# A change to a kernel

A Trainium2 kernel in raw Bass. Each change is traced through the code before it is run; then its result is given, and at the end why.

## The inputs

From the reference program:

~~~python
D_MODEL = 2048
BATCH = 1
SEQ = 256
DEPTH = 2
HEAD_DIM = 128
D_MIX = D_MODEL
N_HEADS_A = 10
N_HEADS_B = 6
N_HEADS_C = 8
N_HEADS_D = 8
IDX_HEADS = 16
IDX_DIM = 64
TOPK_MAX = 256
DILATED = ((128, 1), (512, 4), (2048, 16))
BLOCK = 128
ROPE_THETA = 10000.0
EPS = 1e-6
A_Q = N_HEADS_A * HEAD_DIM
IDX_Q = IDX_HEADS * IDX_DIM
B_W = N_HEADS_B * HEAD_DIM
C_W = N_HEADS_C * HEAD_DIM
D_W = N_HEADS_D * HEAD_DIM
SPLIT0 = (A_Q, HEAD_DIM, HEAD_DIM, IDX_Q, IDX_DIM, IDX_HEADS, B_W, B_W, B_W, D_MIX)
SPLIT1 = (C_W, C_W, C_W, D_W, D_W, D_W, N_HEADS_D, D_MIX)
IN0 = sum(SPLIT0)
IN1 = sum(SPLIT1)
F32 = jnp.float32
DEPTH_2 = 1
MIX_WIDTH = D_MODEL
NSA_HEADS = 8
NSA_KV_HEADS = 2
HEAD_DIM_2 = MIX_WIDTH // 2 // NSA_HEADS
NSA_WIDTH = NSA_HEADS * HEAD_DIM_2
GQA_GROUP = NSA_HEADS // NSA_KV_HEADS
KV_WIDTH = NSA_KV_HEADS * HEAD_DIM_2
ROPE_DIM = HEAD_DIM_2 // 4
ROPE_THETA_2 = 500000.0
CMP_LEN = 32
CMP_STRIDE = 16
CMP_HIDDEN = 2 * HEAD_DIM_2
SEL_LEN = 64
N_GATES = 3
def setup_inputs(seed=0):
    out = dict(first_inputs(seed))
    for name, value in second_inputs(seed + 1).items():
        if name != "x":
            out[name + "_2"] = value
    return out
def setup_inputs(seed=0):
    import zlib
    import numpy as np
    out = dict(_drawn_inputs(seed))
    spreads = {}
    factors = {'norm0': 3.512,
     'norm1': 4.839,
     'ff1_pre_g_2': 4.094,
     'ff1_post_g_2': 5.879,
     'mix_pre_g_2': 3.349,
     'mix_post_g_2': 13.265,
     'cmp_pos_k_2': 6.599,
     'nsa_gate_b_2': 46.309,
     'rg_b_a_2': 54.633,
     'rg_b_i_2': 40.988,
     'attn_out_g_2': 26.37,
     'rec_out_g_2': 26.669,
     'ff2_pre_g_2': 22.841,
     'ff2_post_g_2': 36.728,
     'ple_pre_g_2': 34.367,
     'ple_post_g_2': 25.248,
     'cmp_pos_v_2': 5.906,
     'conv_b_2': 4.946}
    for name, (base, spread) in spreads.items():
        noise = np.random.default_rng([zlib.crc32(name.encode()), seed]).standard_normal(out[name].shape)
        drawn = base * np.exp(spread * noise) if base else spread * noise
        out[name] = __import__('jax').numpy.asarray(drawn.astype(out[name].dtype))
    for name, factor in factors.items():
        out[name] = (out[name] * factor).astype(out[name].dtype)
    return out
~~~

## The kernel

This version passes the check below. Parts that the changes do not touch are left out, as marked.

~~~python
from contextlib import ExitStack
import numpy as np
import concourse.bass as bass
from concourse import mybir
F32 = mybir.dt.float32
F32R = mybir.dt.float32r
I32 = mybir.dt.int32
ACT = mybir.ActivationFunctionType
ALU = mybir.AluOpType
AX_X = mybir.AxisListType.X
P = 128
SEQ = 256
NT = SEQ // P
D = 2048
KC = D // P
BW = 512
UC = 4
UNIT = UC * BW
RAW = 4
PARTS = 2
DFF = 5632
FB = DFF // BW
# ... lines 23 to 65 left out
def build(nc, t):
    blocks = []
    def plan(w, c0, widths, chunks=KC):
        first = len(blocks)
        for width in widths:
            u = blocks[-1][0] + len(blocks[-1][4]) if blocks else 0
            blocks.append((u, w, c0, width, [(k, min(UC, chunks - k)) for k in range(0, chunks, UC)]))
            c0 += width
        return first
    def plan_other(units):
        blocks.append((blocks[-1][0] + len(blocks[-1][4]), None, 0, 0, [None] * units))
        return len(blocks) - 1
    L0_QKV = plan(t["w_in0"], 0, [BW] * 9 + [G0 - 9 * BW])
    L0_GATE = plan(t["w_in0"], G0, [BW] * 4)
    L0_OUT = plan(t["w_out0"], 0, [BW] * 4)
    L1_QKV = plan(t["w_in1"], 0, [BW] * 12)
    L1_GATE = plan(t["w_in1"], FL, [BW] * 3 + [260, 260])
    L1_OUT = plan(t["w_out1"], 0, [BW] * 4)
    FF1 = plan_other(12 * FB)
    MIX_REC = plan(t["w_in_2"], ZG, [BW] * 3 + [268, 268])
    MIX_QKV = plan(t["w_in_2"], 0, [BW] * 5)
    CMP = plan_other(4)
    plan_other(4)
    MIX_OUT = plan(t["w_out_2"], 0, [BW] * 4)
    FF2 = plan_other(12 * FB)
    PLE_GATE = plan(t["w_ple_gate_2"], 0, [BW] * 4)
    PLE_PROJ = plan(t["w_ple_proj_2"], 0, [BW] * 4, 2)
    N_UNITS = blocks[-1][0] + 1
    first_unit = [b[0] for b in blocks]
    pair_of, drains_before, drains = {}, {}, [0, 0]
    for b in range(len(blocks)):
        if b not in (FF1, FF2):
            pair_of[b] = sum(drains) % 2
            drains_before[b] = drains[pair_of[b]]
            drains[pair_of[b]] += 1
    block_of = {}
    for b, blk in enumerate(blocks):
        for n in range(len(blk[4])):
            block_of[blk[0] + n] = (b, n)
    turned_before, gained_before, n_turned, n_gained = {}, {}, 0, 0
    for name, steps, normed in (("n0", 8, True), ("y0", 8, False), ("n1", 8, True), ("y1", 8, False),
                                ("ff1", 8, True), ("h1", 2 * FB, False), ("mix", 8, True), ("attn", 4, True),
                                ("ff2", 8, True), ("h2", 2 * FB, False), ("ple", 8, True), ("p", 2, False)):
        turned_before[name], gained_before[name] = n_turned, n_gained
        n_turned += steps
        n_gained += steps if normed else 0
    with ExitStack() as ctx:
        def sb(name, shape, dt=F32):
            return ctx.enter_context(nc.sbuf_tensor(name, shape, dt))
# ... lines 115 to 123 stand in the diff
        ones = sb("ones", [P, P])
        causal = sb("causal", [P, 3 * P])
        other_mask = sb("other_mask", [P, 3 * P])
        upto = sb("upto", [P, NT, SEQ])
        rope128 = sb("rope128", [P, 2, NT, 64])
        rope64 = sb("rope64", [P, 2, NT, 32])
# ... lines 130 to 136 stand in the diff
        scaled = sb("scaled", [P, 2, BW])
        gained = sb("gained", [P, 2, UC, P])
        h_hi = sb("h_hi", [P, UC, SEQ], F32R)
        h_lo = sb("h_lo", [P, UC, SEQ], F32R)
        ps = ctx.enter_context(nc.psum_tensor("ps", [P, 8, BW], F32))
        z0 = z[:, 0:2 * W0].rearrange("p (t n) -> p t n", t=NT)
        z1 = z[:, 0:2 * W1].rearrange("p (t n) -> p t n", t=NT)
        z2 = z[:, 0:2 * W2].rearrange("p (t n) -> p t n", t=NT)
        rot_a, rot_b = z[:, 13984:14752], z[:, 14752:15520]
        ik_twice = z[:, 15520:15776].rearrange("p (t n) -> p t n", t=NT)
        grow = z[:, 12288:14336]
        out2 = z[:, 2048:6144].rearrange("p (t n) -> p t n", t=NT)
        silu = z[:, 0:1024].rearrange("p (t n) -> p t n", t=NT)
        hid = z[:, 1024:2048].rearrange("p (t n) -> p t n", t=NT)
        ple_gate = z[:, 6144:10240].rearrange("p (t n) -> p t n", t=NT)
        p_in = z[:, 10240:10752].rearrange("p (t n) -> p t n", t=NT)
        qkT = work[:, 0:1024].rearrange("p (b n) -> p b n", b=2)
        neg = work[:, 1024:1792].rearrange("p (b n) -> p b n", b=2)
        prob = work[:, 1792:2560].rearrange("p (b n) -> p b n", b=2)
        probT = work[:, 2560:2944]
        rest_a = work[:, 2944:3456]
        rest_b = work[:, 3456:3840]
        GAIN = {"n0": 0, "n1": 16, "ff1": 32, "mix": 48, "attn": 64, "rec": 72, "ff2": 80, "ple": 96}
        CONV, CONVB, BA, BI, LAM, INV, POSK, POSV = 112, 144, 152, 160, 168, 176, 192, 224
        m4sp = st[:, 0:8]
        ssq, root, rstd, half_rstd, half_square = (st[:, o:o + 2] for o in (8, 10, 12, 14, 28))
        output_rstd, first_rstd, next_factor, next_mean = (st[:, o:o + 2] for o in (30, 178, 180, 182))
        post_ssq, next_ssq, small = (st[:, o:o + 8].rearrange("p (t j) -> p t j", t=NT) for o in (336, 344, 184))
        ff_weighted = z[:, 6144:10240].rearrange("p (t n) -> p t n", t=NT)
        last_weighted = [z[:, o:o + 2 * BW].rearrange("p (t n) -> p t n", t=NT) for o in (0, 1024, 10752, 14336)]
        low = st[:, 16:20].rearrange("p (b n) -> p b n", b=2)
        total = st[:, 20:24].rearrange("p (b n) -> p b n", b=2)
        inv = st[:, 24:26]
        share = st[:, 26:28]
        neg_log_f = st[:, 32:48].rearrange("p (t h) -> p t h", t=NT)
        forget_b, gate_bias = st[:, 48:56], st[:, 56:80]
        nsa_gates = st[:, 80:128].rearrange("p (t h) -> p t h", t=NT)
        best8 = st[:, 128:144].rearrange("p (t n) -> p t n", t=NT)
        idx_w = st[:, 144:176].rearrange("p (t n) -> p t n", t=NT)
# ... lines 176 to 198 left out
        raw_landed = [sem(f"raw_landed_{j}") for j in range(RAW)]
        hi_ready = sem("hi_ready")
        parts_ready = sem("parts_ready")
        parts_used = sem("parts_used")
# ... lines 203 to 235 left out
        for b in range(len(blocks)):
            if b < L0_GATE or L1_QKV <= b < L1_GATE or MIX_REC <= b < CMP:
                drain_kind[b] = "copy"
            elif MIX_OUT <= b < FF2:
                drain_kind[b] = "output"
            elif b < L0_OUT or L1_GATE <= b < L1_OUT:
                gate_no[b] = len(gate_no) + 1
                drain_kind[b] = "gate"
            elif b < L1_QKV or L1_OUT <= b < FF1:
                drain_kind[b] = "residual"
            elif CMP <= b < MIX_OUT:
                drain_kind[b] = "gelu"
            elif PLE_GATE <= b < PLE_PROJ:
                drain_kind[b] = "tanh"
            elif b >= PLE_PROJ:
                drain_kind[b] = "gated"
        def place_of(b):
            _, _, c0, width, _ = blocks[b]
            if b < L0_OUT:
                return z0[:, :, c0:c0 + width]
            if L1_QKV <= b < L1_OUT:
                return z1[:, :, c0:c0 + width]
            if MIX_REC <= b < CMP:
                return z2[:, :, c0:c0 + width]
            if MIX_OUT <= b < FF2 or b >= PLE_PROJ:
                return out2[:, :, c0:c0 + width]
            if b >= PLE_GATE:
                return ple_gate[:, :, c0:c0 + width]
            return res[:, :, c0:c0 + width]
        def added_before(no):
            return no * (4 * FB + 1) + 1
        def summed(b):
            return ps[:, 2 * pair_of[b]:2 * pair_of[b] + 2, 0:blocks[b][3]]
        def each(eng, count, body):
            pairs = count // 2
            if pairs >= 3:
                with eng.Fori(0, pairs) as i:
                    for r in range(2):
                        body(i * 2 + r, i, r)
            else:
                for n in range(2 * pairs):
                    body(n, n // 2, n % 2)
            for n in range(2 * pairs, count):
                body(n, n // 2, n % 2)
        def unit_size(u):
            return 2 * BW if isinstance(u, int) and u >= first_unit[PLE_PROJ] else UNIT
        def drained_before(b, pair):
            return sum(1 for x in pair_of if x < b and pair_of[x] == pair)
        def all_drained(eng, b):
            for pair in range(2):
                eng.wait_ge(drained[pair], drained_before(b, pair))
        jobs = []
        for h in range(10):
            jobs.append((z0, QA + h * HD, KA, VA, "sparse"))
        for h in range(6):
            jobs.append((z0, QB + h * HD, KB + h * HD, VB + h * HD, "dilated"))
        for h in range(8):
            jobs.append((z1, QC + h * HD, KCC + h * HD, VC + h * HD, "stick"))
        for h in range(8):
            jobs.append((z1, QD + h * HD, KD + h * HD, VD + h * HD, "forget"))
        for h in range(8):
            jobs.append((z2, ZQ + h * HD, ZKS + h // 4 * HD, ZVS + h // 4 * HD, "selected"))
            jobs.append((z2, ZQ + h * HD, ZKW + h // 4 * HD, ZVW + h // 4 * HD, "window"))
        beside = [1, 0] * 8 + [3] + [4] * 3 + [3] * 4 + [2] * 7 + [1] + [0] * 16
        def lagging(advance):
            held = [0]
            def before(n):
                if beside[n]:
                    advance(held[0])
            def after(n):
                if beside[n]:
                    advance(beside[n] - 1)
                else:
                    advance(held[0])
                held[0] = 1 if beside[n] else 0
            def flush():
                advance(held[0])
            return before, after, flush
        keys_of = (slice(0, P), slice(P, 3 * P))
        @block.sync
# ... lines 316 to 322 stand in the diff
            def load_block(b):
                u, w, c0, width, units = blocks[b]
                for g, (k0, n) in enumerate(units):
                    if b == L0_QKV:
                        if g == 0:
                            sp.dma_start(ident[:], t["ident"]).then_inc(first_landed, 16)
                            sp.dma_start(cols[:], t["cols"]).then_inc(first_landed, 16)
                        c = slice(g * BW, (g + 1) * BW)
                        sp.dma_start(res[:, :, c], t["x"][:, :, c]).then_inc(x_landed[g], 16)
                    j = (u + g) % RAW
                    load(u + g, j, slot(j, n, width),
                         w[k0 * P:(k0 + n) * P, c0:c0 + width].rearrange("(k p) n -> p k n", p=P), u < RAW)
            def load_run(b, count):
                u, w, c0, width, units = blocks[b]
                def body(n, i, r):
                    for j, (k0, m) in enumerate(units):
                        load(n * 4 + (u + j), j, slot(j, m, width),
                             w[k0 * P:(k0 + m) * P, bass.ds(n * BW + c0, BW)].rearrange("(k p) n -> p k n", p=P))
                each(sp, count, body)
            def load_ff(b, gate, up, down, then):
                u0 = first_unit[b]
                def gate_up(u, i):
                    for m, w in enumerate((gate, up)):
                        for j in range(4):
                            load(u + (4 * m + j), j, slot(j, UC, BW),
                                 w[j * BW:(j + 1) * BW, bass.ds(i * BW, BW)].rearrange("(k p) n -> p k n", p=P))
                def down4(u, i):
                    for j in range(4):
                        load(u + j, j, slot(j, UC, BW),
                             down[bass.ds(i * BW, BW), j * BW:(j + 1) * BW].rearrange("(k p) n -> p k n", p=P))
                gate_up(u0, 0)
                then()
                with sp.Fori(0, FB - 1) as i:
                    gate_up(i * 12 + (u0 + 8), i + 1)
                    down4(i * 12 + (u0 + 16), i)
                down4(u0 + 12 * FB - 4, FB - 1)
            def load_gain(row):
                sp.dma_start(grow, t["rows"][row:row + 1, :].to_broadcast([P, D])).then_inc(grow_landed, 16)
            load_block(L0_QKV)
# ... lines 362 to 367 left out
            sp.wait_ge(group_gated, 4)
            sp.dma_start(other_mask[:], t["strict"]).then_inc(strict_landed, 16)
# ... lines 370 to 372 left out
            for b in range(4):
                load_block(L1_OUT + b)
                if b == 0:
                    sp.wait_ge(group_gated, 8)
                    load_gain(0)
            def ff1_gain():
                sp.wait_ge(res_gained, 4)
                load_gain(1)
            load_ff(FF1, t["ff1_w_gate"], t["ff1_w_up"], t["ff1_w_down"], ff1_gain)
            for b in range(5):
                load_block(MIX_REC + b)
            sp.wait_ge(st_done, turned_before["mix"] + 8)
            for m, name in enumerate(("rg_w_a", "rg_w_i")):
                sp.dma_start(rg[:, m], t[name].rearrange("b i j -> i b j")).then_inc(mix_landed, 16)
            for m, name in enumerate(("cmp_k_w2", "cmp_v_w2")):
                sp.dma_start(cmp_w2[:, m], t[name].rearrange("(k p) n -> p k n", p=P)).then_inc(mix_landed, 16)
            for b in range(5):
                load_block(MIX_QKV + b)
            for m, name in enumerate(("cmp_k_w1", "cmp_v_w1")):
                for j in range(4):
                    load(first_unit[CMP] + 4 * m + j, j, raw[:, j, :].rearrange("p (l n) -> p l n", l=8),
                         t[name][j * 1024:(j + 1) * 1024, :].rearrange("(l p) n -> p l n", p=P))
            for b in range(4):
                load_block(MIX_OUT + b)
                if b == 0:
                    sp.wait_ge(st_scaled, 4)
                    load_gain(2)
            def ff2_gain():
                all_drained(sp, FF2)
                load_gain(3)
                sp.dma_start(p_in, t["p"]).then_inc(p_landed, 16)
            load_ff(FF2, t["ff2_w_gate"], t["ff2_w_up"], t["ff2_w_down"], ff2_gain)
            for b in range(4):
                load_block(PLE_GATE + b)
            sp.wait_ge(grow_used, 2)
            load_gain(4)
            for b in range(4):
                load_block(PLE_PROJ + b)
            for g in range(4):
                sp.wait_ge(res_updated, 24 + 2 * g + 2)
                c = slice(g * BW, (g + 1) * BW)
                sp.dma_start(t["out"][:, :, c], res[:, :, c]).then_inc(out_landed, 16)
            sp.wait_ge(out_landed, 64)
        CONSTANTS = (("causal", causal), ("dilated", other_mask), ("upto", upto),
                     ("rope128", rope128), ("rope64", rope64), ("cmp_ok", cmp_ok),
                     ("positions", position))
        @block.gpsimd
        def _(pool):
            for name, tile in CONSTANTS:
                shape = tile[:]
                if name in ("upto",):
                    shape = shape.rearrange("p t n -> p (t n)")
                if name.startswith("rope"):
                    shape = shape.rearrange("p c t n -> p (c t n)")
                pool.dma_start(shape, t[name]).then_inc(const_landed, 16)
            pool.dma_start(forget_b, t["b_f1"].to_broadcast([P, 8])).then_inc(const_landed, 16)
            pool.dma_start(gate_bias, t["nsa_gate_b"].to_broadcast([P, 24])).then_inc(const_landed, 16)
            nc.gpsimd.memset(ones[:], 1.0).then_inc(made["const_made"], 1)
            pool.wait_ge(group_gated, 8)
            nc.gpsimd.memset(out2, 0.0).then_inc(added, 1)
            pool.wait_ge(made["rec_out_squared"], 1)
            nc.gpsimd.memset(work[:, 0:2048], 0.0).then_inc(made["cmp_cleared"], 1)
            pool.wait_ge(res_updated, 16)
            nc.gpsimd.memset(out2, 0.0).then_inc(added, 1)
        ALL_CONST = 16 * (len(CONSTANTS) + 2)
        @block.tensor
        def _(pe):
# ... lines 440 to 447 stand in the diff
                        s = slice(tt * P, (tt + 1) * P)
                        nc.tensor.matmul(o, x[0][:, k0 + c, s], hi[:, c, 0:width], start=first and c == 0, stop=False)
                        nc.tensor.matmul(o, x[0][:, k0 + c, s], lo[:, c, 0:width], start=False, stop=False)
                        m = nc.tensor.matmul(o, x[1][:, k0 + c, s], hi[:, c, 0:width], start=False,
                                             stop=last and c == n - 1)
                m.then_inc(parts_used, 1)
            def advance(n, x=(x_hi, x_lo)):
                for _ in range(n):
                    u = at[0]
                    b, place = block_of[u]
                    _, _, _, width, units = blocks[b]
                    if place == 0 and drains_before[b]:
                        pe.wait_ge(drained[pair_of[b]], drains_before[b])
                    unit(u, u % RAW, *units[place], width, 2 * pair_of[b], place == 0, place == len(units) - 1, x)
                    at[0] += 1
            def run(b, count):
                u, _, _, width, units = blocks[b]
                def body(n, i, r):
                    pair = pair_of[b + r]
                    pe.wait_ge(drained[pair], i + drains_before[b + r])
                    for j, (k0, m) in enumerate(units):
                        unit(n * 4 + (u + j), j, k0, m, width, 2 * pair, j == 0, j == len(units) - 1)
                each(pe, count, body)
                at[0] = u + 4 * count
            def turn(name, s, chunks, r=None):
                r = s % 2 if r is None else r
                k = s + turned_before[name]
                if not isinstance(k, int) or k >= 2:
                    pe.wait_ge(st_done, k - 1)
                for c, chunk in enumerate(chunks):
                    m = nc.tensor.transpose(ps[:, 6 + r, c * P:(c + 1) * P], chunk, ident[:])
                m.then_inc(st_turned, 1)
            def turn_group(name, g, src, ready):
                for tt in range(NT):
                    ready(2 * g + tt)
                    turn(name, 2 * g + tt, [src(tt, g * UC + c) for c in range(UC)])
            def staged(name, g, groups=4):
                pe.wait_ge(st_done, turned_before[name] + 2 * min(g + 1, groups))
            def first_block(name, src, ready, next_unit, groups=4):
# ... lines 487 to 623 left out
            def first_gate_unit(b):
                def unit_of(g):
                    if g == 0:
                        pe.wait_ge(drained[1], drained_before(b, 1))
                    u = first_unit[b] + g
                    unit(u, u % RAW, g * UC, UC, BW, 2, g == 0, g == 3)
                return unit_of
            def feed_forward(b, no, hname):
                u0 = first_unit[b]
                h0 = no * FB
                a0 = added_before(no)
                def product(u, bank):
                    for j in range(4):
                        unit(u + j, j, j * UC, UC, BW, bank, j == 0, j == 3)
                def turn_hidden(i):
                    pe.wait_ge(hid_ready, i + (h0 + 1))
                    pe.wait_ge(added, i * 4 + a0)
                    for s in range(2):
                        turn(hname, i * 2 + s, [hid[:, s, c * P:(c + 1) * P] for c in range(UC)], s)
                def down(u, i):
                    pe.wait_ge(st_done, i * 2 + (turned_before[hname] + 2))
                    for j in range(4):
                        if j >= 2:
                            pe.wait_ge(added, i * 4 + (a0 + j - 1))
                        unit(u + j, j, 0, UC, BW, 4 + 2 * (j % 2), True, True, (h_hi, h_lo))
# ... lines 649 to 659 left out
            last_and_first_block("ff1", of_res, lambda s: pe.wait_ge(res_gained, s // 2 + 1), first_gate_unit(FF1))
            feed_forward(FF1, 0, "h1")
# ... lines 662 to 670 left out
                        i = nc.tensor.transpose(ps[:, 4 + b // 2, (b % 2) * SEQ + tt * P:(b % 2) * SEQ + (tt + 1) * P],
                                                z2[:, tt, c0 + b * P:c0 + (b + 1) * P], ident[:])
                return i
            turn_channels(ZX).then_inc(made["rec_x_turned"], 1)
            advance(2)
            pe.wait_ge(made["rec_padded"], 1)
            turn_channels(ZY).then_inc(made["rec_y_turned"], 1)
            advance(4)
            pe.wait_ge(made["rec_y_gelu"], 1)
            pe.wait_ge(made["rec_conv"], 1)
            pe.wait_ge(mix_landed, 64)
            for m, (done, free) in enumerate((("rec_r_product", None), ("rec_i_product", "rec_r_tanh"))):
                if free:
                    pe.wait_ge(made[free], 1)
                for b in range(LB):
                    i = nc.tensor.matmul(ps[:, 4 + b // 2, (b % 2) * SEQ:(b % 2 + 1) * SEQ], rg[:, m, b, :],
                                         by_block(r1)[:, b, :], start=True, stop=True)
                i.then_inc(made[done], 1)
                advance(2)
            advance(4)
            pe.wait_ge(made["rec_out_squared"], 1)
            for b in range(LB):
                i = nc.tensor.matmul(ps[:, 4, 0:SEQ], ones[:], by_block(r2)[:, b, :], start=b == 0, stop=b == LB - 1)
            i.then_inc(made["rec_summed"], 1)
            advance(2)
            pe.wait_ge(rotated, 3)
            pe.wait_ge(made["rec_norm_root"], 1)
            for m, c0 in enumerate((ZKC, ZVC)):
                for g in range(2):
                    for tt in range(NT):
                        i = nc.tensor.transpose(ps[:, 4 + m, g * SEQ + tt * P:g * SEQ + (tt + 1) * P],
                                                z2[:, tt, c0 + g * HD:c0 + (g + 1) * HD], ident[:])
                i.then_inc(made["cmp_turned"], 1)
            advance(2)
            xf = [x[:].rearrange("p k s -> p (k s)") for x in (x_hi, x_lo)]
            for m in range(2):
                b = CMP + m
                pe.wait_ge(made["cmp_lo"], m + 1)
                pe.wait_ge(drained[pair_of[b]], drains_before[b])
# ... lines 710 to 716 stand in the diff
                        nc.tensor.matmul(o, xf[0][:, c:c + 32], hi[:, l, :], start=j + l == 0, stop=False)
                        nc.tensor.matmul(o, xf[0][:, c:c + 32], lo[:, l, :], start=False, stop=False)
                        i = nc.tensor.matmul(o, xf[1][:, c:c + 32], hi[:, l, :], start=False, stop=j == 3 and l == 7)
                    i.then_inc(parts_used, 1)
            at[0] = first_unit[MIX_OUT]
            for m in range(2):
                pe.wait_ge(drained[pair_of[CMP + m]], drains_before[CMP + m] + 1)
                for k in range(2):
                    i = nc.tensor.transpose(ps[:, 6, 64 * m + 32 * k:64 * m + 32 * k + 32],
                                            cmp_hid[m][:, k * P:(k + 1) * P], ident[0:32, 0:32])
            i.then_inc(made["cmp_hid_turned"], 1)
            pe.wait_ge(made["cmp_hidT_ready"], 1)
            for k in range(2):
                nc.tensor.matmul(ps[:, 7, 0:32], cmp_w2[:, 0, k, :], cmp_hidT[0][:, 32 * k:32 * k + 32],
                                 start=k == 0, stop=k == 1)
            for g in range(2):
                for k in range(2):
                    i = nc.tensor.matmul(ps[0:NCMP, 7, P * (g + 1):P * (g + 2)],
                                         cmp_hidT[1][:, 32 * k + 16 * g:32 * k + 16 * g + NCMP], cmp_w2[:, 1, k, :],
                                         start=k == 0, stop=k == 1)
            i.then_inc(made["cmp_kv_made"], 1)
            pe.wait_ge(made["cmp_kv_ready"], 1)
            pe.wait_ge(rotated, 4)
            heads(32, 48)
            pe.wait_ge(made["cmp_weighted"], 1)
            pe.wait_ge(out_written, 48)
            for h in range(8):
                if h:
                    pe.wait_ge(made["cmp_p_copied"], h)
                for tt in range(NT):
                    c = 240 + (2 * h + tt) * NCMP
                    i = nc.tensor.transpose(ps[0:NCMP, 5, tt * P:(tt + 1) * P], rest_a[:, c:c + NCMP], ident[:])
                i.then_inc(made["cmp_p_turned"], 1)
                pe.wait_ge(made["cmp_p_copied"], h + 1)
                if h:
                    pe.wait_ge(made["cmp_added"], h)
                for tt in range(NT):
                    i = nc.tensor.matmul(ps[:, 6, tt * HD:(tt + 1) * HD], probT[0:NCMP, tt * P:(tt + 1) * P],
                                         cmp_v[0:NCMP, h // 4, :], start=True, stop=True)
                i.then_inc(made["cmp_mixed"], 1)
            pe.wait_ge(y_ready, 1)
            pe.wait_ge(made["rec_lo"], 1)
            first_block("attn", lambda tt, c: scaled[:, tt, c % UC * P:(c % UC + 1) * P],
                        lambda s: pe.wait_ge(st_scaled, s + 1), next_in_plan, 2)
            advance(12)
            first_block("ff2", of_res, updated(1), first_gate_unit(FF2))
            feed_forward(FF2, 1, "h2")
            first_block("ple", of_res, updated(2), next_in_plan)
            advance(12)
            pe.wait_ge(p_landed, 16)
            for s in range(2):
                turn("p", s, [p_in[:, s, c * P:(c + 1) * P] for c in range(2)])
            pe.wait_ge(st_done, turned_before["p"] + 2)
            advance(4, (h_hi, h_lo))
        @block.scalar
        def _(act):
            at = [0]
            chain = [0]
            norms = [0]
            def link(ins):
                chain[0] += 1
                ins.then_inc(act_chain, 1)
# ... lines 779 to 788 stand in the diff
            def split_next(u):
                if u < N_UNITS:
                    split_hi(u, u % RAW)
            def drain(b):
                kind = drain_kind[b]
                if kind == "residual":
                    act.wait_ge(drained[pair_of[b]], drains_before[b] + 1)
                    if b >= L1_OUT:
                        squares(res_block(b - L1_OUT), post_ssq, b - L1_OUT, first_squared)
                    else:
                        squares(res_block(b - L0_OUT), next_ssq, b - L0_OUT)
                if kind == "gated":
                    act.wait_ge(drained[pair_of[b]], drains_before[b] + 1)
                    squares([place_of(b)[:, tt] for tt in range(NT)], post_ssq, b - PLE_PROJ)
                if kind in ("residual", "gated"):
                    return
                act.wait_ge(parts_used, first_unit[b] + len(blocks[b][4]))
                if kind == "copy":
                    for tt in range(NT):
                        i = nc.scalar.activation(place_of(b)[:, tt], summed(b)[:, tt], ACT.Copy,
                                                 scale=rstd[:, tt:tt + 1])
                    i.then_inc(drained[pair_of[b]], 1)
                elif kind == "output":
                    j = b - MIX_OUT
                    squares([summed(b)[:, tt] for tt in range(NT)], post_ssq, j, output_squared)
                elif kind == "gate":
                    skip = 8 if b == L1_GATE else 0
                    for tt in range(NT):
                        if skip:
                            nc.scalar.activation(place_of(b)[:, tt, 0:skip], summed(b)[:, tt, 0:skip], ACT.Copy,
                                                 scale=rstd[:, tt:tt + 1])
                        i = nc.scalar.activation(place_of(b)[:, tt, skip:], summed(b)[:, tt, skip:], ACT.Tanh,
                                                 scale=half_rstd[:, tt:tt + 1])
                    i.then_inc(gate_tanh, 1)
                elif kind == "tanh":
                    for tt in range(NT):
                        i = nc.scalar.activation(place_of(b)[:, tt], summed(b)[:, tt], ACT.Tanh,
                                                 scale=half_rstd[:, tt:tt + 1])
                    i.then_inc(drained[pair_of[b]], 1)
# ... lines 828 to 830 left out
            def squares(rows, sums, j, done=None):
# ... lines 832 to 834 left out
                if done is None:
# ... lines 836 to 839 left out
            def mean_of(sums, scale, bias, dst):
                for tt in range(NT):
                    link(nc.scalar.activation(small[:, tt, :], sums[:, tt, :], ACT.Copy, scale=scale, bias=bias / 4,
# ... lines 843 to 849 left out
            def advance(n, held=False):
                for _ in range(n):
                    u = at[0]
                    if not held:
                        split_next(u + PARTS)
                    b, place = block_of[u]
                    if place == len(blocks[b][4]) - 1:
                        drain(b)
                    at[0] += 1
            def run(b, count, zz, c0):
                u = first_unit[b]
                def body(n, i, r):
                    splits(n * 4 + (u + 2), 2, 4)
                    pair = pair_of[b + r]
                    act.wait_ge(parts_used, n * 4 + (u + 4))
                    for tt in range(NT):
                        k = nc.scalar.activation(zz[:, tt, bass.ds(n * BW + c0, BW)], ps[:, 2 * pair + tt, :],
                                                 ACT.Copy, scale=rstd[:, tt:tt + 1])
# ... lines 868 to 870 left out
            def rms(src, n):
                for tt in range(NT):
                    link(nc.scalar.activation(work[:, 0:n], src(tt), ACT.Square, accum_out=ssq[:, tt:tt + 1]))
                link(nc.scalar.activation(root, ssq, ACT.Copy, scale=1.0 / n, bias=EPS))
# ... lines 875 to 887 left out
            def hi_group(name, g, gain=True):
                for s in (2 * g, 2 * g + 1):
                    dst = x_hi[:, g * UC:(g + 1) * UC, (s % 2) * P:(s % 2 + 1) * P]
                    if gain:
                        act.wait_ge(st_gained, gained_before[name] + s + 1)
                        nc.scalar.activation(dst, gained[:, s % 2], ACT.Copy).then_inc(st_hi, 1)
                    else:
                        act.wait_ge(st_turned, turned_before[name] + s + 1)
                        nc.scalar.activation(dst, ps[:, 6 + s % 2, :].rearrange("p (k n) -> p k n", k=UC),
                                             ACT.Copy).then_inc(st_hi, 1)
# ... lines 898 to 924 left out
            def copy_qk(n):
# ... lines 926 to 929 left out
                if kind == "forget":
# ... lines 931 to 933 left out
                    for tt in range(NT):
                        nc.scalar.activation(rest_a[:, tt * SEQ:(tt + 1) * SEQ], upto[:, tt, :], ACT.Copy,
                                             scale=neg_log_f[:, tt, h:h + 1])
                nc.scalar.activation(qkT[:, n % 2, :], ps[:, 7, :], ACT.Copy).then_inc(qk_copied, 1)
# ... lines 938 to 976 left out
            def copy_idx(p):
# ... lines 978 to 980 left out
                if p == 0:
                    nc.scalar.activation(probT[:, 0:SEQ], ps[:, 7, SEQ:2 * SEQ], ACT.Copy)
                nc.scalar.activation(qkT[:, p % 2, 0:SEQ], ps[:, 7, 0:SEQ], ACT.Copy).then_inc(idx_copied, 1)
# ... lines 984 to 1031 left out
            def feed_forward(b, no, hname):
                u0 = first_unit[b]
                h0 = no * FB
                def hidden_hi(i):
                    for s in range(2):
                        act.wait_ge(st_turned, i * 2 + (turned_before[hname] + s + 1))
                        nc.scalar.activation(h_hi[:, :, s * P:(s + 1) * P],
                                             ps[:, 6 + s, :].rearrange("p (k n) -> p k n", k=UC),
                                             ACT.Copy).then_inc(st_hi, 1)
                def gate_tanhs(u, i):
                    act.wait_ge(parts_used, u + 4)
                    if not isinstance(i, int) or i or h0:
# ... lines 1044 to 1066 left out
            feed_forward(FF1, 0, "h1")
# ... lines 1068 to 1076 left out
            nc.scalar.activation(r_pad[:, :, 3:3 + SEQ], four(), ACT.Copy).then_inc(made["rec_padded"], 1)
# ... lines 1078 to 1102 left out
            link(nc.scalar.activation(r0[:, 0:SEQ], ps[:, 4, 0:SEQ], ACT.Copy, scale=1.0 / LRU, bias=EPS))
# ... lines 1104 to 1106 left out
            for m in range(2):
                act.wait_ge(made["cmp_summed"], m + 1)
                nc.scalar.activation(xf[:, 1024 * m:1024 * (m + 1)], cmp_x[m], ACT.Copy).then_inc(made["cmp_hi"], 1)
            advance(2)
            act.wait_ge(made["rec_ready"], 1)
            nc.scalar.activation(x_hi[:, LB:2 * LB, :], by_block(r1), ACT.Copy).then_inc(made["rec_hi"], 1)
# ... lines 1113 to 1116 left out
            for m in range(2):
                i = nc.scalar.activation(cmp_hidT[m], ps[:, 6, 64 * m:64 * m + 64], ACT.Copy)
            i.then_inc(made["cmp_hidT_ready"], 1)
            act.wait_ge(made["cmp_kv_made"], 1)
            nc.scalar.activation(cmp_kT, ps[:, 7, 0:32], ACT.Copy)
            nc.scalar.activation(cmp_v[0:NCMP], ps[0:NCMP, 7, P:3 * P].rearrange("p (g n) -> p g n", g=2),
                                 ACT.Copy).then_inc(made["cmp_kv_ready"], 1)
# ... lines 1124 to 1126 left out
            for h in range(8):
                act.wait_ge(made["cmp_p_turned"], h + 1)
                if h:
                    act.wait_ge(made["cmp_mixed"], h)
                nc.scalar.activation(probT[0:NCMP, 0:SEQ], ps[0:NCMP, 5, 0:SEQ],
                                     ACT.Copy).then_inc(made["cmp_p_copied"], 1)
            act.wait_ge(y_ready, 1)
            rms(lambda tt: o_attn[:, tt, :], LRU)
            act.wait_ge(rstd_ready, norms[0])
            for g in range(2):
                for tt in range(NT):
                    if g:
                        act.wait_ge(st_turned, turned_before["attn"] + tt + 1)
                    nc.scalar.activation(scaled[:, tt, :], o_attn[:, tt, g * BW:(g + 1) * BW], ACT.Copy,
                                         scale=rstd[:, tt:tt + 1]).then_inc(st_scaled, 1)
                hi_group("attn", g)
            advance(15)
            advance(1, held=True)
            output_root(1.0 / D, EPS)
            first_block("ff2", norm=updated_norm(1), held=True)
            feed_forward(FF2, 1, "h2")
            first_block("ple", norm=updated_norm(2), held=True)
            advance(12)
            for s in range(2):
                act.wait_ge(st_turned, turned_before["p"] + s + 1)
                nc.scalar.activation(h_hi[:, 0:2, s * P:(s + 1) * P],
                                     ps[:, 6 + s, 0:2 * P].rearrange("p (k n) -> p k n", k=2),
                                     ACT.Copy).then_inc(st_hi, 1)
            advance(4)
            output_root(1.0 / D, 4 * EPS)
        @block.vector
        def _(dve):
            at = [0]
            chain = [0]
            norms = [0]
            V = nc.vector
            def link(ins):
                chain[0] += 1
                ins.then_inc(dve_chain, 1)
                dve.wait_ge(dve_chain, chain[0])
# ... lines 1167 to 1173 stand in the diff
                    split_lo(u + k, (j0 + k) % RAW)
            def drain(b):
                kind = drain_kind[b]
                done = lambda: dve.wait_ge(parts_used, first_unit[b] + len(blocks[b][4]))
                if kind == "residual":
                    done()
                    V.scalar_tensor_tensor(place_of(b), summed(b), 0.5, place_of(b), ALU.mult,
                                           ALU.add).then_inc(drained[pair_of[b]], 1)
                elif kind == "output":
                    done()
                    dve.wait_ge(grow_landed, 48)
                    j = b - MIX_OUT
                    dve.wait_ge(output_squared, j + 1)
                    V.tensor_tensor(place_of(b), summed(b), gain_row(j), ALU.mult).then_inc(drained[pair_of[b]], 1)
                elif kind == "gate":
                    skip = 8 if b == L1_GATE else 0
                    dve.wait_ge(gate_tanh, gate_no[b])
                    V.scalar_tensor_tensor(place_of(b)[:, :, skip:], place_of(b)[:, :, skip:], 1.0,
                                           summed(b)[:, :, skip:], ALU.add, ALU.mult).then_inc(drained[pair_of[b]], 1)
                elif kind == "gated":
                    done()
                    c0, width = blocks[b][2:4]
                    V.scalar_tensor_tensor(place_of(b), ple_gate[:, :, c0:c0 + width], 1.0, summed(b), ALU.add,
                                           ALU.mult).then_inc(drained[pair_of[b]], 1)
                    dve.wait_ge(drained[pair_of[b]], drains_before[b] + 1)
                    dve.wait_ge(grow_landed, 80)
                    j = b - PLE_PROJ
                    V.tensor_tensor(last_weighted[j], place_of(b), gain_row(j),
                                    ALU.mult)
            def gain_row(j):
                return grow[:, j * BW:(j + 1) * BW].unsqueeze(1).to_broadcast([P, NT, BW])
            def split_next(u):
                if u < N_UNITS:
                    split_lo(u, u % RAW)
            def advance(n, held=False):
                for _ in range(n):
                    u = at[0]
                    if not held:
                        split_next(u + PARTS)
                    b, place = block_of[u]
                    if place == len(blocks[b][4]) - 1:
                        drain(b)
                    at[0] += 1
            def run(b, count):
                u = first_unit[b]
                each(dve, count, lambda n, i, r: splits(n * 4 + (u + 2), 2, 4))
                at[0] = u + 4 * count
            def reciprocal_root(dst=None):
                norms[0] += 1
                dve.wait_ge(root_ready, norms[0])
                if dst is not None:
# ... lines 1225 to 1230 left out
            def lo_group(name, g, gain=True, between=None):
                banks = [ps[:, 6 + tt, :].rearrange("p (k n) -> p k n", k=UC) for tt in range(NT)]
                if gain:
                    for tt in range(NT):
                        dve.wait_ge(st_turned, turned_before[name] + 2 * g + tt + 1)
                        column = cols[:, GAIN[name] + g * UC:GAIN[name] + (g + 1) * UC]
                        V.tensor_tensor(gained[:, tt], banks[tt], column.unsqueeze(2).to_broadcast([P, UC, P]),
# ... lines 1238 to 1240 left out
                for tt in range(NT):
                    dve.wait_ge(st_hi, turned_before[name] + 2 * g + tt + 1)
                    c = (slice(None), slice(g * UC, (g + 1) * UC), slice(tt * P, (tt + 1) * P))
# ... lines 1244 to 1283 left out
            def rotate(zz, tt, c0, n, step, half, cos, sin, last=None):
# ... lines 1285 to 1292 left out
                if last is None:
# ... lines 1294 to 1486 left out
            def feed_forward(b, no, hname):
                u0 = first_unit[b]
                h0 = no * FB
                def hidden_lo(i):
                    for s in range(2):
                        dve.wait_ge(st_hi, i * 2 + (turned_before[hname] + s + 1))
                        V.tensor_tensor(h_lo[:, :, s * P:(s + 1) * P],
                                        ps[:, 6 + s, :].rearrange("p (k n) -> p k n", k=UC),
                                        h_hi[:, :, s * P:(s + 1) * P].bitcast(F32), ALU.subtract).then_inc(st_done, 1)
                def product(u, i):
# ... lines 1497 to 1500 left out
                    dve.wait_ge(parts_used, u + 8)
# ... lines 1502 to 1505 left out
                def down_added(u, i, j):
                    dve.wait_ge(parts_used, u + (j + 1))
# ... lines 1508 to 1535 left out
            feed_forward(FF1, 0, "h1")
# ... lines 1537 to 1540 left out
            link(V.tensor_copy(pos_f, position[:]))
# ... lines 1542 to 1751 left out
~~~

## The check

Each version is built for the chip and then run in the instruction-level simulator with its race detector on. The run must end, and the outputs must be finite and agree with the reference within bounds. A version can fail by a data race, a semaphore race, a deadlock, NaN or inf, wrong values, a read of memory that it has not written, or a refusal by the build. The simulator fills memory that was never written with NaN and refuses most reads of bytes that still belong to an earlier tile.

## Change 1, to the kernel above

~~~diff
--- before.py
+++ after.py
@@ -115,9 +115,10 @@
         def sem(name):
             return ctx.enter_context(nc.semaphore(name))
         res = sb("res", [P, NT, D])
+        with nc.sbuf_tensor("w_lo", [P, RAW, UNIT], F32R) as w_lo:
+            pass
         raw = sb("raw", [P, RAW, UNIT])
-        w_hi = sb("w_hi", [P, PARTS, UNIT], F32R)
-        w_lo = sb("w_lo", [P, PARTS, UNIT], F32R)
+        w_hi = sb("w_hi", [P, RAW, UNIT], F32R)
         x_hi = sb("x_hi", [P, KC, SEQ], F32R)
         x_lo = sb("x_lo", [P, KC, SEQ], F32R)
         ident = sb("ident", [P, P])
@@ -130,7 +131,7 @@
         cols = sb("cols", [P, 256])
         st = sb("st", [P, 416])
         cmp_ok = sb("cmp_ok", [P, 8 * NT * NCMP])
-        position = sb("position", [P, NT], I32)
+        position = sb("position", [P, 16], I32)[:, 0:NT]
         z = sb("z", [P, 2 * W1])
         with nc.sbuf_tensor("work", [P, 4096], F32) as work:
             pass
@@ -316,7 +317,7 @@
         def _(sp):
             def load(u, j, dst, src, first=False):
                 if not first:
-                    sp.wait_ge(parts_ready, u - (RAW - 1))
+                    sp.wait_ge(parts_used, u - (RAW - 1))
                 sp.dma_start(dst, src).then_inc(raw_landed[j], 16)
             def slot(j, chunks, width):
                 return raw[:, j, :].rearrange("p (k n) -> p k n", k=UC)[:, 0:chunks, 0:width]
@@ -440,8 +441,8 @@
             at = [0]
             def unit(u, j, k0, n, width, bank, first, last, x=(x_hi, x_lo)):
                 pe.wait_ge(parts_ready, u + 1)
-                hi = w_hi[:, j % PARTS, :].rearrange("p (k n) -> p k n", k=UC)
-                lo = w_lo[:, j % PARTS, :].rearrange("p (k n) -> p k n", k=UC)
+                hi = w_hi[:, j, :].rearrange("p (k n) -> p k n", k=UC)
+                lo = w_lo[:, j, :].rearrange("p (k n) -> p k n", k=UC)
                 for c in range(n):
                     for tt in range(NT):
                         o = ps[:, bank + tt, 0:width]
@@ -710,7 +711,7 @@
                 for j in range(4):
                     u = first_unit[b] + j
                     pe.wait_ge(parts_ready, u + 1)
-                    hi, lo = (w[:, j % PARTS, :].rearrange("p (l n) -> p l n", l=8) for w in (w_hi, w_lo))
+                    hi, lo = (w[:, j, :].rearrange("p (l n) -> p l n", l=8) for w in (w_hi, w_lo))
                     for l in range(8):
                         c = 1024 * m + (8 * j + l) * 32
                         o = ps[0:32, 2 * pair_of[b], 0:256]
@@ -779,10 +780,8 @@
                 act.wait_ge(act_chain, chain[0])
             def split_hi(u, j):
                 act.wait_ge(raw_landed[j], u * 4 + (16 - 4 * j))
-                if not isinstance(u, int) or u >= PARTS:
-                    act.wait_ge(parts_used, u - (PARTS - 1))
                 n = unit_size(u)
-                nc.scalar.activation(w_hi[:, j % PARTS, 0:n], raw[:, j, 0:n], ACT.Copy).then_inc(hi_ready, 1)
+                nc.scalar.activation(w_hi[:, j, 0:n], raw[:, j, 0:n], ACT.Copy).then_inc(hi_ready, 1)
             def splits(u, j0, n):
                 for k in range(n):
                     split_hi(u + k, (j0 + k) % RAW)
@@ -1167,7 +1166,7 @@
             def split_lo(u, j):
                 dve.wait_ge(hi_ready, u + 1)
                 n = unit_size(u)
-                V.tensor_tensor(w_lo[:, j % PARTS, 0:n], raw[:, j, 0:n], w_hi[:, j % PARTS, 0:n].bitcast(F32),
+                V.tensor_tensor(w_lo[:, j, 0:n], raw[:, j, 0:n], w_hi[:, j, 0:n].bitcast(F32),
                                 ALU.subtract).then_inc(parts_ready, 1)
             def splits(u, j0, n):
                 for k in range(n):
~~~

### Trace

1. Hunks in order.
- Allocation: `w_lo` becomes `[P, RAW, UNIT]`, opened and closed before `raw`. `w_hi` grows from 2 to 4 slots.
- `position` becomes a `[:, 0:NT]` slice of a `[P, 16]` tensor.
- `load` waits on `parts_used` instead of `parts_ready`, with the same number `u - (RAW - 1)`.
- `unit` and the CMP loop index `w_hi` and `w_lo` by `j`, not `j % PARTS`.
- `split_hi` loses its `parts_used` wait and writes `w_hi[:, j]`.
- `split_lo` reads `raw[:, j]` and `w_hi[:, j]`, and writes `w_lo[:, j]`.

2. Addresses. `w_lo` takes 4·2048·4 = 32768 bytes after `res` and is released. `raw` is the next allocation and also takes 32768 bytes, so slot j of both covers the same 8192 bytes. The untouched `work` block has this shape: 16384 bytes are released, then `scaled`, `gained`, `h_hi` and `h_lo` (4·4096 = 16384) take them. The handle is therefore usable after its block closes. The sharing looks intended, and the ordering must support it.

3. Space in bytes per partition:
- `res` 16384, `raw` 32768, `w_hi` 32768, `x_hi` and `x_lo` 32768: 114688.
- `ident` and `ones` 1024, both masks 3072, `upto` 2048, ropes 1536: 122368.
- `cols` 1024, `st` 1664, `cmp_ok` 960 with NCMP = 15, `position` 64: 126080.
- `z`, with W1 = 6144 + 2056 = 8200, is 65600: 191680. The last four add 16384: 208064.

The Trainium skill (SBUF page) leaves about 208 KiB usable, or 212992 bytes. The weight tensors total 98304 bytes new against 65536 old if `w_lo` were counted separately. With the alias the new total is 65536, so only `position` grows, by 56 bytes. It fits.

4. `position` is now a view. It is used as `tile[:]` in the constants loop and as `position[:]` in `V.tensor_copy(pos_f, position[:])`. Views are already indexed with fewer indices than dimensions, as in `summed(b)[:, tt]`, so `[:]` on a view is ordinary. The DMA still writes NT = 2 columns, the ones later read. The other 14 are not exposed by the name.

5. In-place subtraction. `V.tensor_tensor(w_lo[:, j, 0:n], raw[:, j, 0:n], w_hi[:, j, 0:n].bitcast(F32), ALU.subtract)` has output and first input on identical addresses. Can a two-port mode overwrite unread input? The VectorE notes in the Trainium skill give `tensor_tensor` no 2×_2P mode, and fp32 runs at 1×. Each element is read before its own result goes back to that address, with no offset between them. Both SBUF inputs start at partition 0, so their quadrants agree. The form is legal.

6. Does VectorE overwrite `raw[j]` while ScalarE still reads it? `split_hi(u)` attaches `hi_ready` to the activation that reads `raw`, and `split_lo(u)` begins with `dve.wait_ge(hi_ready, u + 1)`. For u = 0 the value is 1, for u = 5 it is 6. The increment marks completion, so the read has finished. No later line shown re-reads `raw` for the original weight.

7. Does a load overwrite `w_lo[j]` while TensorE reads it? Load u = 4 waits `parts_used` ≥ 1, and unit 0's last matmul supplies that. Load 5 waits for 2, load 103 waits for 100, so units 0 to 99 are done and slot 3's former user, 99, is included. Matmuls complete in program order, so the increment covers all earlier reads of the slot. Loads 0 to 3 pass `first` true and meet empty slots. The old signal `parts_ready` would have been too early; the new one closes it.

8. The removed wait guarded `w_hi`. `split_hi(4)` writes slot 0, whose readers are TensorE unit 0 and `split_lo(0)`. It waits `raw_landed[0]` ≥ 4·4 + 16 = 32, the second load of that slot. That load was issued after `parts_used` ≥ 1, and TensorE unit 0 itself waited for `parts_ready` ≥ 1. Both reads are ordered through the DMA. For u = 7, j = 3: 28 + 16 − 12 = 32, again the second load. Only one load of a slot is in flight, so all 16 engine increments are its own.

9. Slot numbering. `unit(u, u % RAW, ...)`, `run`, `product`, `down` and CMP all use j = 0..3 starting from a first unit that is a multiple of 4: each block before PLE_PROJ has four units, the feed-forward blocks have 132, and CMP has four twice. PLE_PROJ has one unit per block and goes through `u % RAW`. Writer and reader agree on `j`.

10. Narrow units. Blocks of width 336, 260 or 268 leave tails unloaded, while the splits process all 2048 columns. Those tails now hold earlier low parts, which are finite, since units 0 to 3 of `L0_QKV` filled every slot. TensorE reads `0:width` only. PLE_PROJ loads two chunks, and `unit_size` gives 1024, exactly the loaded bytes.

11. Can the split engines deadlock? At step u they split u+2. The old code needed `parts_used` ≥ u+1; the new load needs ≥ u−1. ScalarE and VectorE therefore depend on less TensorE progress than before, in loops as well.

12. SP is later by two units at most: load u formerly implied `parts_used` ≥ u−4−1 through the split wait, and now needs u−3. The DMAs queued behind loads matter.
- `load_gain(0)` follows unit L1_OUT+3, which needs all gate units of layer 1 consumed; its gain is for the later residual.
- `ff1_gain` follows the load of u0+7, which needs four gate units used. Those need `res_gained` and the already loaded gain 0, and gain 1 itself waits `res_gained` 4.
- `rg` follows MIX_REC unit 19, needing 16 of its units used. Of MIX_QKV's 20 units, 4+4+2+2 = 12 are advanced after the `mix_landed` wait, so MIX_REC is fully consumed before it.
- `load_gain(2)` follows MIX_OUT+3, needing all CMP units used; they precede `attn`.
- `load_gain(4)` follows three used PLE_GATE blocks, and its consumer is the later gated drain.

Lines 362 to 372 are partly left out, so the loads next to the `strict` DMA cannot be counted. No cycle appears in the printed ones.

13. `parts_used` has a single incrementing engine and only rises, so the added SP waiter brings no ambiguity between increments.

14. Weighing. The riskiest access is the DMA into bytes TensorE reads as `w_lo`; `sp.wait_ge(parts_used, u - (RAW - 1))` closes it. The in-place subtraction is closed by `hi_ready` and equal addresses. The remaining doubt lies in unprinted SP lines. The forecast is that the version passes.

Verdict before the run: it passes the check (chance of passing: 88 in 100).

### Result

The version read memory that it had not written, or went out of bounds.

~~~text
RuntimeError: Attempt to read data for sbuf tensor raw (id: 8) accessed memory that's potentially conflicting with
  - w_lo (line 118, 
~~~

## Trying a fix

The cut message reports a read through `raw`, id 8, of bytes belonging to `w_lo`, allocated at its line 118. `load_block` writes only `slot(j, n, width)`. For width 336, 176 columns of each 512-column chunk stay unloaded, but `split_hi` and `split_lo` read 2048 elements. Once `split_lo` writes `w_lo[:, j, 0:n]`, the new aliasing gives those tails to `w_lo`; the next narrow load does not reclaim them. Widths 260 and 268 repeat this. Each split must read only loaded bytes. Integer units can use block width. A symbolic `run` likely looks ahead into the 336-column block, so loading all 512 columns there is safer: 4608 + 512 is below IN0 = 6992. The last 260-column block cannot widen, since 7940 + 512 exceeds IN1 = 8200.

~~~diff
--- before.py
+++ after.py
@@ -281,4 +281,10 @@
         def unit_size(u):
             return 2 * BW if isinstance(u, int) and u >= first_unit[PLE_PROJ] else UNIT
+        def loaded_part(w, u, j):
+            b = block_of[u][0] if isinstance(u, int) else FF1
+            width = blocks[b][3]
+            if b < L0_GATE or width in (0, BW):
+                return w[:, j, 0:unit_size(u)]
+            return w[:, j, :].rearrange("p (k n) -> p k n", k=UC)[:, :, 0:width]
         def drained_before(b, pair):
             return sum(1 for x in pair_of if x < b and pair_of[x] == pair)
@@ -324,4 +330,6 @@
             def load_block(b):
                 u, w, c0, width, units = blocks[b]
+                if b < L0_GATE:
+                    width = BW
                 for g, (k0, n) in enumerate(units):
                     if b == L0_QKV:
@@ -781,6 +789,5 @@
             def split_hi(u, j):
                 act.wait_ge(raw_landed[j], u * 4 + (16 - 4 * j))
-                n = unit_size(u)
-                nc.scalar.activation(w_hi[:, j, 0:n], raw[:, j, 0:n], ACT.Copy).then_inc(hi_ready, 1)
+                nc.scalar.activation(loaded_part(w_hi, u, j), loaded_part(raw, u, j), ACT.Copy).then_inc(hi_ready, 1)
             def splits(u, j0, n):
                 for k in range(n):
@@ -1166,6 +1173,5 @@
             def split_lo(u, j):
                 dve.wait_ge(hi_ready, u + 1)
-                n = unit_size(u)
-                V.tensor_tensor(w_lo[:, j, 0:n], raw[:, j, 0:n], w_hi[:, j, 0:n].bitcast(F32),
+                V.tensor_tensor(loaded_part(w_lo, u, j), loaded_part(raw, u, j), loaded_part(w_hi, u, j).bitcast(F32),
                                 ALU.subtract).then_inc(parts_ready, 1)
             def splits(u, j0, n):
~~~

The 336-column block now fills all 512 columns per chunk, so symbolic and integer splits read landed bytes. The 260- and 268-column splits touch only loaded columns, which also cover TensorE's `0:width`. Semaphore counts and allocations stay unchanged. The risks are a left-out symbolic split reaching another narrow block, a bitcast refused on a stepped view, and the unprinted SP lines with the later `parts_used` wait. The printed lines favour a pass. Chance of passing: 82 in 100.

The patched version passed the check.

The pass confirms that the stale tail reads are gone; the patched version was not run on a chip. The patch removes the refused reads with the aliasing intact. It only quiets the check: TensorE never reads the tails, so by the printed code the outputs are the same without it. It gives up a little traffic: each unit of the 336-column block loads 704 columns that TensorE never uses. That hunk rests on a guess about left-out lines, the symbolic `run` look-ahead, so its need is not proven. The printed lines show no further place to mend.

## Why change 1 failed

The checker's ownership rule decides the case: a write through one name takes the bytes, and most reads through the other name, this one included, are refused until a write through that name takes them back. Before change 1 `raw` had bytes of its own, and its tails held older `raw` data. TensorE reads only `0:width`, and the load chain orders the tail accesses, so by the code a chip would compute the same values.

The trace in hindsight. Step 10 went wrong. It found the exact bytes: "Those tails now hold earlier low parts, which are finite". It then closed on finiteness and on TensorE reading `0:width`. That settles the numbers, not the check, whose stated rule refuses most reads of bytes that still belong to an earlier tile. `n = unit_size(u)` beside `slot(j, n, width)` showed the mismatch before the run.

Step 2 also stopped early. It concluded that the handle stays usable after its block closes, but did not ask which name owned the bytes at each later read. Step 6 looked for later reads only of the original weight; the tail read by the slot's next narrow split is another kind. Step 14 left its doubt in unprinted SP lines, although the deciding lines are printed. The space sum in step 3 recounts correctly, and the order that steps 7 and 8 derive held in the passing run of the patched version.

To carry over. When a released buffer is laid over one that DMAs refill, compare the extent of every read with the extent of the latest refill for the narrowest block. Under this checker most reads of a tail last written through the other name are refused, even if its values are finite and never used.
